# Short-convolution row shift moved from a DRAM round trip to SBUF-to-SBUF copies with a two-row carry

A Trainium2 kernel in raw Bass, reviewed for correctness before it was run.

## The reference

~~~python
import math
import jax, jax.numpy as jnp
from jax import lax
import numpy as np
D_MODEL = 1024
BATCH = 1
SEQ = 1024
DEPTH = 1
EPS = 1e-6
D_CONV = D_MODEL // 2
CONV_K = 3
HEAD_DIM = 64
N_HEADS = (D_MODEL // 2) // HEAD_DIM
N_KV_HEADS = 2
GQA_GROUP = N_HEADS // N_KV_HEADS
D_ATTN = N_HEADS * HEAD_DIM
D_KV = N_KV_HEADS * HEAD_DIM
WINDOW = 128
BLK = 128
D_MIX = D_CONV + D_ATTN
D_IN_PROJ = 3 * D_CONV + D_ATTN + 2 * D_KV
N_EXPERTS = 64
TOP_K = 8
N_GROUPS = 8
TOPK_GROUPS = 4
D_EXPERT = D_MODEL // 4
ROUTED_SCALE = 2.5
MOE_BLK = 128
kernel_name = "hymba_conv_swa_sink_alibi_moe_block"
def _alibi_slopes(n_heads):
    return np.array([2.0 ** (-8.0 * (h + 1) / n_heads) for h in range(n_heads)], dtype=np.float32)
def rms_norm(x, w):
    xf = x.astype(jnp.float32)
    y = xf * lax.rsqrt(jnp.mean(xf * xf, axis=-1, keepdims=True) + EPS)
    return (y * w.astype(jnp.float32)).astype(x.dtype)
def short_conv_mixer(b_gate, c_gate, h, conv_w):
    S = h.shape[1]
    u = c_gate * h
    u_pad = jnp.pad(u, ((0, 0), (CONV_K - 1, 0), (0, 0)))
    v = conv_w[0] * u_pad[:, 0:S]
    for k in range(1, CONV_K):
        v = v + conv_w[k] * u_pad[:, k:k + S]
    return b_gate * v
def sliding_window_attention(q, k, v, sinks):
    Bsz, S = q.shape[0], q.shape[1]
    nb = S // BLK
    qb = q.reshape(Bsz, nb, BLK, N_KV_HEADS, GQA_GROUP, HEAD_DIM)
    kb = k.reshape(Bsz, nb, BLK, N_KV_HEADS, HEAD_DIM)
    vb = v.reshape(Bsz, nb, BLK, N_KV_HEADS, HEAD_DIM)
    pad = ((0, 0), (1, 0), (0, 0), (0, 0), (0, 0))
    kk = jnp.concatenate([jnp.pad(kb, pad)[:, :-1], kb], axis=2)
    vv = jnp.concatenate([jnp.pad(vb, pad)[:, :-1], vb], axis=2)
    s = jnp.einsum('bnqhgd,bnkhd->bhgnqk', qb, kk,
                   preferred_element_type=jnp.float32) * (HEAD_DIM ** -0.5)
    qi = jnp.arange(BLK)[:, None]
    kj = jnp.arange(2 * BLK)[None, :]
    dist = qi - kj + BLK
    key_pos = jnp.arange(nb)[:, None, None] * BLK - BLK + kj[None]
    mask = (dist >= 0)[None] & (dist < WINDOW)[None] & (key_pos >= 0)
    slopes = jnp.asarray(_alibi_slopes(N_HEADS)).reshape(N_KV_HEADS, GQA_GROUP)
    bias = -slopes[:, :, None, None, None] * dist.astype(jnp.float32)[None, None, None]
    s = jnp.where(mask, s + bias, -jnp.inf)
    sink = jnp.broadcast_to(
        sinks.astype(jnp.float32).reshape(1, N_KV_HEADS, GQA_GROUP, 1, 1, 1),
        s.shape[:-1] + (1,))
    p = jax.nn.softmax(jnp.concatenate([s, sink], axis=-1), axis=-1)[..., :-1]
    o = jnp.einsum('bhgnqk,bnkhd->bnqhgd', p.astype(vv.dtype), vv)
    return o.reshape(Bsz, S, N_HEADS * HEAD_DIM)
def swiglu(x, w_gate, w_up, w_down):
    return (jax.nn.silu(x @ w_gate) * (x @ w_up)) @ w_down
def moe_ffn(xf, w_router, router_bias, w_eg, w_eu, w_ed, w_sg, w_su, w_sd):
    N, D = xf.shape
    scores = jax.nn.sigmoid(xf.astype(jnp.float32) @ w_router.astype(jnp.float32))
    biased = scores + router_bias.astype(jnp.float32)
    grp = biased.reshape(N, N_GROUPS, N_EXPERTS // N_GROUPS)
    grp_score = lax.top_k(grp, 2)[0].sum(-1)
    _, top_groups = lax.top_k(grp_score, TOPK_GROUPS)
    group_mask = jax.nn.one_hot(top_groups, N_GROUPS, dtype=jnp.float32).sum(1) > 0
    expert_mask = jnp.repeat(group_mask, N_EXPERTS // N_GROUPS, axis=1)
    _, top_idx = lax.top_k(jnp.where(expert_mask, biased, -jnp.inf), TOP_K)
    top_w = jnp.take_along_axis(scores, top_idx, axis=1)
    top_w = top_w / jnp.sum(top_w, axis=-1, keepdims=True) * ROUTED_SCALE
    A = N * TOP_K
    flat_e = top_idx.reshape(-1)
    flat_tok = jnp.repeat(jnp.arange(N, dtype=jnp.int32), TOP_K)
    flat_w = top_w.reshape(-1)
    order = jnp.argsort(flat_e)
    sorted_e = flat_e[order]
    counts = jnp.bincount(flat_e, length=N_EXPERTS)
    starts = jnp.cumsum(counts) - counts
    padded = (counts + MOE_BLK - 1) // MOE_BLK * MOE_BLK
    pad_end = jnp.cumsum(padded)
    pad_start = pad_end - padded
    dest = pad_start[sorted_e] + (jnp.arange(A) - starts[sorted_e])
    n_blocks = -(-A // MOE_BLK) + N_EXPERTS
    P = n_blocks * MOE_BLK
    buf_tok = jnp.full((P,), N, dtype=jnp.int32).at[dest].set(flat_tok[order])
    buf_w = jnp.zeros((P,), jnp.float32).at[dest].set(flat_w[order])
    block_e = jnp.clip(jnp.searchsorted(pad_end, jnp.arange(n_blocks) * MOE_BLK, side='right'),
                       0, N_EXPERTS - 1)
    x_pad = jnp.concatenate([xf, jnp.zeros((1, D), xf.dtype)], axis=0)
    def expert_block(args):
        tok, e = args
        xb = x_pad[tok]
        return swiglu(xb, w_eg[e], w_eu[e], w_ed[e])
    y = lax.map(expert_block, (buf_tok.reshape(n_blocks, MOE_BLK), block_e)).reshape(P, D)
    y = y * buf_w[:, None].astype(y.dtype)
    routed = jnp.zeros((N + 1, D), y.dtype).at[buf_tok].add(y)[:N]
    return routed + swiglu(xf, w_sg, w_su, w_sd)
def setup_inputs(seed: int = 0) -> dict:
    key = jax.random.key(seed)
    ks = jax.random.split(key, 20)
    f32 = jnp.float32
    nrm = lambda k, shape, scale: jax.random.normal(k, shape, f32) * scale
    gain = lambda k, shape: 1.0 + 0.02 * jax.random.normal(k, shape, f32)
    L = DEPTH
    return {
        "x": jax.random.normal(ks[0], (BATCH, SEQ, D_MODEL), f32),
        "mix_norm_w": gain(ks[1], (L, D_MODEL)),
        "w_in": nrm(ks[2], (L, D_MODEL, D_IN_PROJ), D_MODEL ** -0.5),
        "conv_w": nrm(ks[3], (L, CONV_K, D_CONV), CONV_K ** -0.5),
        "q_norm_w": gain(ks[4], (L, HEAD_DIM)),
        "k_norm_w": gain(ks[5], (L, HEAD_DIM)),
        "sinks": nrm(ks[6], (L, N_HEADS), 0.5),
        "conv_out_norm_w": gain(ks[7], (L, D_CONV)),
        "attn_out_norm_w": gain(ks[8], (L, D_ATTN)),
        "w_out": nrm(ks[9], (L, D_MIX, D_MODEL), D_MIX ** -0.5),
        "ffn_norm_w": gain(ks[10], (L, D_MODEL)),
        "w_router": nrm(ks[11], (L, D_MODEL, N_EXPERTS), D_MODEL ** -0.5),
        "router_bias": nrm(ks[12], (L, N_EXPERTS), 0.01),
        "w_exp_gate": nrm(ks[13], (L, N_EXPERTS, D_MODEL, D_EXPERT), D_MODEL ** -0.5),
        "w_exp_up": nrm(ks[14], (L, N_EXPERTS, D_MODEL, D_EXPERT), D_MODEL ** -0.5),
        "w_exp_down": nrm(ks[15], (L, N_EXPERTS, D_EXPERT, D_MODEL), D_EXPERT ** -0.5),
        "w_sh_gate": nrm(ks[16], (L, D_MODEL, D_EXPERT), D_MODEL ** -0.5),
        "w_sh_up": nrm(ks[17], (L, D_MODEL, D_EXPERT), D_MODEL ** -0.5),
        "w_sh_down": nrm(ks[18], (L, D_EXPERT, D_MODEL), D_EXPERT ** -0.5),
    }
def reference(x, mix_norm_w, w_in, conv_w, q_norm_w, k_norm_w, sinks, conv_out_norm_w,
              attn_out_norm_w, w_out, ffn_norm_w, w_router, router_bias, w_exp_gate,
              w_exp_up, w_exp_down, w_sh_gate, w_sh_up, w_sh_down):
    Bsz, S, D = x.shape
    for l in range(DEPTH):
        u = rms_norm(x, mix_norm_w[l])
        proj = u @ w_in[l]
        b_gate, c_gate, h, q, k, v = jnp.split(
            proj, np.cumsum([D_CONV, D_CONV, D_CONV, D_ATTN, D_KV]).tolist(), axis=-1)
        y_conv = short_conv_mixer(b_gate, c_gate, h, conv_w[l])
        q = rms_norm(q.reshape(Bsz, S, N_HEADS, HEAD_DIM), q_norm_w[l])
        k = rms_norm(k.reshape(Bsz, S, N_KV_HEADS, HEAD_DIM), k_norm_w[l])
        v = v.reshape(Bsz, S, N_KV_HEADS, HEAD_DIM)
        y_attn = sliding_window_attention(q, k, v, sinks[l])
        y_mix = jnp.concatenate([rms_norm(y_conv, conv_out_norm_w[l]),
                                 rms_norm(y_attn, attn_out_norm_w[l])], axis=-1)
        x = x + y_mix @ w_out[l]
        xn = rms_norm(x, ffn_norm_w[l]).reshape(Bsz * S, D)
        x = x + moe_ffn(xn, w_router[l], router_bias[l], w_exp_gate[l], w_exp_up[l],
                        w_exp_down[l], w_sh_gate[l], w_sh_up[l], w_sh_down[l]).reshape(Bsz, S, D)
    return x
_drawn_inputs = setup_inputs
def setup_inputs(seed=0):
    import zlib
    import numpy as np
    out = dict(_drawn_inputs(seed))
    spreads = {}
    factors = {}
    for name, (base, spread) in spreads.items():
        noise = np.random.default_rng([zlib.crc32(name.encode()), seed]).standard_normal(out[name].shape)
        drawn = base * np.exp(spread * noise) if base else spread * noise
        out[name] = __import__('jax').numpy.asarray(drawn.astype(out[name].dtype))
    for name, factor in factors.items():
        out[name] = (out[name] * factor).astype(out[name].dtype)
    return out
~~~

## The kernel before

This version passed the check below.

Parts that the change does not touch are left out, as marked.

~~~python
from contextlib import ExitStack
import concourse.bass as bass
from concourse import mybir
F32 = mybir.dt.float32
BF16 = mybir.dt.bfloat16
I32 = mybir.dt.int32
ALU = mybir.AluOpType
ACT = mybir.ActivationFunctionType
AX = mybir.AxisListType
P = 128
EPS = 1e-6
BIG = 1e30
SCALE_ROUTED = 2.5
class Tile:
    def __init__(self, t):
        self.t, self.par, self.buf, self.use = t, t % 2, (t + 1) % 3, t // 3 + 1
        self.rows = slice(t * P, (t + 1) * P)
def hymba_moe(nc, x, mix_norm_w, w_in, conv_w, q_norm_w, k_norm_w, sinks, conv_out_norm_w, attn_out_norm_w,
              w_out, ffn_norm_w, w_router, router_bias, w_exp_gate, w_exp_up, w_exp_down, w_sh_gate, w_sh_up,
              w_sh_down, out):
    S, D = x.shape[1], x.shape[2]
    DC = conv_w.shape[2]
    HD = q_norm_w.shape[1]
    NH = sinks.shape[1]
    DA = NH * HD
    DIN = w_in.shape[2]
    DKV = (DIN - 3 * DC - DA) // 2
    NKV = DKV // HD
    HP = NH // NKV
    NE = w_router.shape[2]
    FE = w_exp_gate.shape[3]
    NG, TOPG, TOPK = 8, 4, 8
    EG = NE // NG
    NT = S // P
    KT = D // P
    FT = FE // P
    assert NT == 8 and KT == 8 and NKV == 2 and DC == DA == 512 and FT == 2
    HB = P // 2
    JMAX = S * TOPK // P + NE // 2
    JT = JMAX + 6
    MIN_JOBS = S * TOPK // P
    NSLOT = 4
    NSH = NT
    SLOTW = 3 * KT * FE
    x2, out2 = x[0], out[0]
    mixw_d, convw_d = mix_norm_w[0], conv_w[0]
    with ExitStack() as ctx:
        def sb(name, shape, dt=F32):
            return ctx.enter_context(nc.sbuf_tensor(name, shape, dt))
        def sem(name):
            return ctx.enter_context(nc.semaphore(name))
        u_dram = nc.dram_tensor("u_dram", [S + 2, DC], F32).ap()
        xn_dram = nc.dram_tensor("xn_dram", [S, D], F32).ap()
        x1_dram = nc.dram_tensor("x1_dram", [S, D], F32).ap()
        table = nc.dram_tensor("slot_table", [NE * S, 2], F32).ap()
        psP = ctx.enter_context(nc.psum_tensor("psP", [P, 2, 512], F32))
        psT = ctx.enter_context(nc.psum_tensor("psT", [P, 8, 128], F32))
        psW = ctx.enter_context(nc.psum_tensor("psW", [P, 4, 512], F32))
        WIN = KT * DIN
        wts = sb("wts", [P, WIN + KT * D])
        w_in_sb = wts[:, 0:WIN].rearrange("p (k n) -> p k n", k=KT)
        w_out_sb = wts[:, WIN:WIN + KT * D].rearrange("p (k n) -> p k n", k=KT)
        assert WIN == 3 * SLOTW and KT * D >= SLOTW
        ident = sb("ident", [P, P])
        minus_half = sb("minus_half", [P, 16])
        ones_bf = sb("ones_bf", [P, P], BF16)
        tri_bf = sb("tri_bf", [P, P], BF16)
        upper_bf = sb("upper_bf", [NE, 2 * NE], BF16)
        gtri = sb("gtri", [P, NG, NG])
        bias = sb("bias", [P, NH, 2 * P])
        iota_j = sb("iota_j", [NE, 2 * JT])
        mixw = sb("mixw", [P, KT])
        outw = sb("outw", [P, KT])
        qw = sb("qw", [P, 1])
        kw = sb("kw", [P, 1])
        sink = sb("sink", [P, NH])
        convw = sb("convw", [P, 3, DC])
        ffnw = sb("ffnw", [P, D])
        rbias = sb("rbias", [P, NE])
        wr = sb("wr", [P, KT, NE])
        zrow = sb("zrow", [2, DC])
        one_col = sb("one_col", [P, 1])
        AREA = 14 * 1024
        area = sb("area", [P, AREA])
        at = [0]
        def cut(words):
            at[0] += words
            assert at[0] <= AREA
            return area[:, at[0] - words:at[0]]
        x_sb = cut(3 * D).rearrange("p (b n) -> p b n", b=3)
        s_sb = cut(NH * 2 * P).rearrange("p (h k) -> p h k", h=NH)
        pT = cut(NH * 2 * P).rearrange("p (h k) -> p h k", k=P)
        xn = cut(D)
        uT = cut(D).rearrange("p (k n) -> p k n", k=KT)
        yT = xnT = cut(D).rearrange("p (k n) -> p k n", k=KT)
        ys = cut(DC + DA)
        y_conv, y_attn = ys[:, 0:DC], ys[:, DC:DC + DA]
        c_sb, h_sb, b_sb, q_sb = cut(DC), cut(DC), cut(DC), cut(DA)
        u1, u2 = cut(DC), cut(DC)
        setup = pT.rearrange("p h k -> p (h k)")
        dist_i = setup[:, 0:2 * P].bitcast(I32)
        dist = setup[:, 2 * P:4 * P]
        far = setup[:, 4 * P:6 * P]
        far_b = setup[:, 6 * P:8 * P]
        iota_ji = setup[0:NE, 8 * P:8 * P + 2 * JT].bitcast(I32)
        eo_i = setup[:, 10 * P:10 * P + NE].bitcast(I32)
        kv_sb = sb("kv_sb", [P, 2, 2 * DKV])
        u_sb = c_sb
        kn = sb("kn", [P, DKV])
        qT = sb("qT", [P, HP, P])
# ... lines 111 to 153 left out
        GUW = KT * FE
# ... lines 155 to 180 left out
        s_wout_ld = sem("wout_ld")
        s_init_st = sem("init_st")
        s_u_st = sem("u_st")
        s_u_ld = sem("u_ld")
        s_xn_st = sem("xn_st")
        x1_st = [sem(f"x1_st{b}") for b in range(2)]
# ... lines 187 to 255 left out
        carried = {e.engine: sem(f"carried_{n}") for n, e in
                   (("sp", nc.sync), ("pool", nc.gpsimd), ("dve", nc.vector))}
        N_CONST = 11
        GROUPS = [("c", DC, DC), ("h", 2 * DC, DC), ("b", 0, DC), ("q", 3 * DC, DA), ("kv", 3 * DC + DA, 2 * DKV)]
        NGR = len(GROUPS)
        N_RT = NG + 17
        N_SL = 5
        CD = 13
        J_TAB = 3
        tiles = [Tile(t) for t in range(NT)]
        def front(step):
            for T in tiles:
                N = tiles[T.t + 1] if T.t + 1 < NT else None
                NN = tiles[T.t + 2] if T.t + 2 < NT else None
                step(T, N, NN, tiles[T.t - 1] if T.t else None)
        def routed_jobs(eng, c, jobs):
            pairs = eng.value_load(n_jobs[0:1, 2 + c:3 + c], min_val=MIN_JOBS // 2 - c, max_val=JMAX // 2)
            full = eng.value_load(n_jobs[0:1, 4 + c:5 + c], min_val=MIN_JOBS // 4 - c, max_val=JMAX // 4)
            with eng.Fori(0, full) as i:
                jobs(i * 2, (0, 1))
                jobs(i * 2 + 1, (0, 1))
            two = eng.alloc_register(f"two_{c}")
            eng.reg_load(two, n_jobs[0:1, 6 + c:7 + c])
            with eng.If_ne(two, 0):
                jobs(full * 2, (0, 1))
            one = eng.alloc_register(f"one_{c}")
            eng.reg_load(one, n_jobs[0:1, 8 + c:9 + c])
            with eng.If_ne(one, 0):
                jobs(pairs, (0,))
            return one
        def carry(eng):
            eng.sem_inc(carried[eng.engine], 1)
        def bc(ap, shape):
            return ap.to_broadcast(shape)
        block = ctx.enter_context(nc.Block())
        @block.sync
        def _(sp):
            def load_x(T):
                sp.dma_start(x_sb[:, T.buf], x2[T.rows, :]).then_inc(x_ld[T.buf], 16)
            load_x(tiles[0])
            for g, (_, c0, n) in enumerate(GROUPS):
                sp.dma_start(w_in_sb[:, :, c0:c0 + n], w_in[0].rearrange("(k p) n -> p k n", p=P)[:, :, c0:c0 + n]) \
                  .then_inc(win_ld[g], 16)
                if g == 2:
                    sp.wait_ge(s_const_pool, 15)
            load_x(tiles[1])
            sp.dma_start(w_out_sb, w_out[0].rearrange("(k p) n -> p k n", p=P)).then_inc(s_wout_ld, 16)
            load_x(tiles[2])
            sp.wait_ge(s_const_dve, 5)
            sp.dma_start(table.rearrange("(p q j) c -> p q (j c)", p=P, q=NE * S // (P * P)),
                         bc(tabT[:, 0:P, :].rearrange("p j c -> p (j c)").unsqueeze(1), [P, NE * S // (P * P), 2 * P])) \
              .then_inc(s_init_st, 16)
            sp.dma_start(u_dram[0:2, :], zrow[:, :]).then_inc(s_init_st, 16)
            sp.wait_ge(s_init_st, 32)
            def shift_u(T):
                sp.wait_ge(s_u_ready, T.t + 1)
                sp.dma_start(u_dram[T.t * P + 2:(T.t + 1) * P + 2, :], u_sb).then_inc(s_u_st, 16)
                sp.wait_ge(s_u_st, (T.t + 1) * 16)
                if T.t:
                    sp.wait_ge(s_conv, T.t * 6)
                sp.dma_start(u1, u_dram[T.t * P + 1:(T.t + 1) * P + 1, :]).then_inc(s_u_ld, 16)
                sp.dma_start(u2, u_dram[T.t * P:(T.t + 1) * P, :]).then_inc(s_u_ld, 16)
            shift_u(tiles[0])
            def step(T, N, NN, B):
                if B and NN:
                    sp.wait_ge(x1_st[B.par], (B.t // 2 + 1) * 16)
                    sp.wait_ge(s_xn_ready, T.t * 3)
                    load_x(NN)
                if N:
                    shift_u(N)
            front(step)
            def load_gu(slot, gate, up):
                w = wts[:, slot * SLOTW:slot * SLOTW + 2 * GUW]
                sp.dma_start(w[:, 0:GUW], gate.rearrange("(p k) f -> p (k f)", k=KT)).then_inc(gu_ld[slot], 16)
                sp.dma_start(w[:, GUW:2 * GUW], up.rearrange("(p k) f -> p (k f)", k=KT)).then_inc(gu_ld[slot], 16)
            def load_dn(slot, down):
                w = wts[:, slot * SLOTW + 2 * GUW:(slot + 1) * SLOTW]
                sp.dma_start(w, down.rearrange("(p k) f -> p (k f)", k=FT)).then_inc(dn_ld[slot], 16)
            def load_w(slot, gate, up, down):
                load_gu(slot, gate, up)
                load_dn(slot, down)
            sp.wait_ge(s_proj, NT * NGR)
            load_w(0, w_sh_gate[0], w_sh_up[0], w_sh_down[0])
            load_w(1, w_exp_gate[0, 0], w_exp_up[0, 0], w_exp_down[0, 0])
            load_w(2, w_exp_gate[0, 1], w_exp_up[0, 1], w_exp_down[0, 1])
            def shared_rows(j, par):
                sp.dma_start(xg[:, par], xn_dram[bass.ds(j * P, P), :]).then_inc(r_ld[par], 16)
            sp.wait_ge(s_x1_ready, NT)
            sp.wait_ge(s_xn_st, 16 * (NT - 1))
            sp.wait_ge(x1_st[0], 8 * NT)
            shared_rows(0, 0)
            shared_rows(1, 1)
            sp.wait_ge(s_xn_st, 16 * NT)
            sp.wait_ge(x1_st[1], 8 * NT)
            sp.wait_ge(s_pv, NT)
            load_w(3, w_exp_gate[0, 2], w_exp_up[0, 2], w_exp_down[0, 2])
            def shared_out(j, par):
                sp.wait_ge(s_y_ready, j + 1)
                sp.dma_start(out2[bass.ds(j * P, P), :], ysb[:, par]).then_inc(sh_st[par], 16)
            for j in range(NSH):
                if j + 2 < NSH:
                    sp.wait_ge(s_xg_t, j + 1)
                    shared_rows(j + 2, j % 2)
                if j >= 1:
                    shared_out(j - 1, (j - 1) % 2)
            def expert(w, e):
                return w[0, bass.ds(e, 1)].rearrange("a k f -> (a k) f")
            sp.wait_ge(s_down, NSH)
            load_w(0, w_exp_gate[0, 3], w_exp_up[0, 3], w_exp_down[0, 3])
            shared_out(NSH - 1, (NSH - 1) % 2)
            sp.wait_ge(s_n_jobs, 4)
            with sp.Fori(0, (NE - NSLOT) // NSLOT) as i:
                for k in range(NSLOT):
                    e = i * NSLOT + NSLOT + k
# ... lines 370 to 381 left out
        def _(pool):
# ... lines 383 to 389 left out
            nc.gpsimd.affine_select(out=ident[:, :], in_=ident[:, :], compare_op=ALU.not_equal, fill=1.0, base=0,
                                    pattern=[[-1, P]], channel_multiplier=1).then_inc(s_const_pool, 1)
            def rsqrt(out_, in_, n, sem_, before):
                pool.wait_ge(sem_, before)
                nc.gpsimd.tensor_tensor(out_, in_, minus_half[:, 0:n], ALU.pow).then_inc(sem_, 1)
            def rsqrt_x(T):
                rsqrt(st_x[:, 2:3], st_x[:, 1:2], 1, s_x_rms, T.t * 2 + 1)
            rsqrt_x(tiles[0])
            const(outw[:, 0:KT // 2], conv_out_norm_w[0].rearrange("(k p) -> p k", p=P))
            const(outw[:, KT // 2:KT], attn_out_norm_w[0].rearrange("(k p) -> p k", p=P))
            for h in range(NKV):
                const(qw[h * HD:(h + 1) * HD, :], q_norm_w[0].rearrange("(p a) -> p a", a=1))
                const(kw[h * HD:(h + 1) * HD, :], k_norm_w[0].rearrange("(p a) -> p a", a=1))
            const(sink[:, :], sinks[0].partition_broadcast(P))
            const(convw[:, :, :].rearrange("p k n -> p (k n)"), conv_w[0].rearrange("k n -> (k n)").partition_broadcast(P))
            const(ffnw[:, :], ffn_norm_w[0].partition_broadcast(P))
            const(rbias[:, :], router_bias[0].partition_broadcast(P))
            const(wr[:, :, :].rearrange("p k n -> p (k n)"), w_router[0].rearrange("(p k) n -> p (k n)", k=KT))
            nc.gpsimd.memset(ones_bf[:, :], 1.0).then_inc(s_const_pool, 1)
            nc.gpsimd.memset(tri_bf[:, :], 1.0).then_inc(s_const_pool, 1)
            nc.gpsimd.memset(upper_bf[:, :], 1.0).then_inc(s_const_pool, 1)
            nc.gpsimd.memset(gtri[:, :, :], 1.0).then_inc(s_const_pool, 1)
            pool.wait_ge(s_const_pool, 7)
            nc.gpsimd.affine_select(out=tri_bf[:, :], in_=tri_bf[:, :], compare_op=ALU.is_gt, fill=0.0, base=0,
                                    pattern=[[1, P]], channel_multiplier=-1).then_inc(s_const_pool, 1)
            nc.gpsimd.affine_select(out=upper_bf[:, 0:NE], in_=upper_bf[:, 0:NE], compare_op=ALU.is_gt, fill=0.0,
                                    base=0, pattern=[[1, NE]], channel_multiplier=-1).then_inc(s_const_pool, 1)
            nc.gpsimd.affine_select(out=upper_bf[:, NE:2 * NE], in_=upper_bf[:, NE:2 * NE], compare_op=ALU.is_ge,
                                    fill=0.0, base=0, pattern=[[1, NE]], channel_multiplier=-1) \
                .then_inc(s_const_pool, 1)
            nc.gpsimd.affine_select(out=gtri[:, :, :], in_=gtri[:, :, :], compare_op=ALU.is_gt, fill=0.0, base=0,
                                    pattern=[[1, NG], [-1, NG]], channel_multiplier=0).then_inc(s_const_pool, 1)
            nc.gpsimd.iota(dist_i, pattern=[[-P, 2], [-1, P]], base=P, channel_multiplier=1) \
                .then_inc(s_const_pool, 1)
            nc.gpsimd.iota(iota_ji, pattern=[[1, 2], [2, JT]], base=0, channel_multiplier=0).then_inc(s_const_pool, 1)
            nc.gpsimd.iota(eo_i, pattern=[[S, NE]], base=0, channel_multiplier=0).then_inc(s_const_pool, 1)
            nc.gpsimd.iota(tok_i[:, :, :], pattern=[[P, NT], [0, 8]], base=0, channel_multiplier=1) \
                .then_inc(s_const_pool, 1)
            def store(T):
                pool.wait_ge(s_xn_ready, (T.t + 1) * 3)
                pool.dma_start(xn_dram[T.rows, :], xn).then_inc(s_xn_st, 16)
                pool.dma_start(x1_dram[T.rows, :], x_sb[:, T.buf]).then_inc(x1_st[T.par], 16)
            def rsqrt_qk(T):
                rsqrt(st_q[:, 2, :], st_q[:, 1, :], NH + NKV, s_qk_norm, T.t * 8 + 5)
            def rsqrt_yc(T):
                rsqrt(st_y[:, 2, 0:1], st_y[:, 1, 0:1], 1, s_yc_rms, T.t * 2 + 1)
            def rsqrt_ya(T):
                rsqrt(st_y[:, 2, 1:2], st_y[:, 1, 1:2], 1, s_ya_rms, T.t * 2 + 1)
            def rsqrt_xn(T):
                rsqrt(st_n[:, 2:3], st_n[:, 1:2], 1, s_xn_ready, T.t * 3 + 1)
            def scatter_slots(t):
                if t == 0:
                    pool.wait_ge(s_init_st, 32)
                if t + 3 < NT:
                    pool.wait_ge(s_u_ld, 32 * (t + 4))
                pool.wait_ge(s_slots, N_SL * (t + 1))
                for j in range(8):
                    n = t * 8 + j
                    pool.indirect_dma_start(out=table[:, :],
                                            out_offset=bass.IndirectOffsetOnAxis(ap=slot_i[:, n:n + 1], axis=0),
                                            in_=pay[:, t, j, :], in_offset=None).then_inc(s_sc_tab, 16)
            rsqrt_qk(tiles[0])
            rsqrt_x(tiles[1])
            rsqrt_yc(tiles[0])
            def step(T, N, NN, B):
                if B:
                    rsqrt_xn(B)
                    store(B)
                if T.t >= 2:
                    scatter_slots(T.t - 2)
                rsqrt_ya(T)
                if N:
                    rsqrt_qk(N)
                if NN:
                    rsqrt_x(NN)
                if N:
                    rsqrt_yc(N)
            front(step)
            rsqrt_xn(tiles[-1])
            store(tiles[-1])
            scatter_slots(NT - 2)
            scatter_slots(NT - 1)
            pool.wait_ge(s_sc_tab, 16 * NT * 8)
            pool.wait_ge(s_jobrow, 4)
            for b in range(2):
                pool.indirect_dma_start(out=tabT[0:JMAX, b * HB:(b + 1) * HB, :].rearrange("p j c -> p (j c)"),
                                        out_offset=None, in_=table.rearrange("(r j) c -> r (j c)", j=HB),
                                        in_offset=bass.IndirectOffsetOnAxis(ap=jobrow_i[:, b:b + 1], axis=0),
                                        bounds_check=NE * S // HB - 1, oob_is_err=False).then_inc(s_jobs_ld, 16)
            def gather(j, par, copies):
                pool.wait_ge(s_xg_t, j - 1)
                nc.gpsimd.tensor_copy(gidx[:, par:par + 1], tab_i[:, bass.ds(j - NSH, 1)]).then_inc(s_idx_cp, 1)
                pool.wait_ge(s_idx_cp, copies + 1)
                carry(pool)
                pool.indirect_dma_start(out=xg[:, par], out_offset=None, in_=xn_dram[:, :],
                                        in_offset=bass.IndirectOffsetOnAxis(ap=gidx[:, par:par + 1], axis=0),
                                        bounds_check=S - 1, oob_is_err=False).then_inc(g_ld[par], 16)
            def scatter(j, par, copies):
                nc.gpsimd.tensor_copy(sidx[0][:, par:par + 1], tab_i[0:HB, bass.ds(j - NSH, 1)]).then_inc(s_idx_cp, 1)
                nc.gpsimd.tensor_copy(sidx[1][:, par:par + 1], tabB_i[:, bass.ds(j - NSH, 1)]).then_inc(s_idx_cp, 1)
                pool.wait_ge(s_idx_cp, copies + 2)
                pool.wait_ge(s_y_ready, j + 1)
                for b in range(2):
                    pool.wait_ge(sh_st[b], 8 * NSH)
                for b in range(2):
                    r = slice(b * HB, (b + 1) * HB)
                    pool.wait_ge(s_added[b], (j - NSH) * 16)
                    carry(pool)
                    pool.indirect_dma_start(out=(out2, x1_dram)[b][:, :],
                                            out_offset=bass.IndirectOffsetOnAxis(ap=sidx[b][:, par:par + 1], axis=0),
                                            in_=ysb[r, par], in_offset=None, bounds_check=S - 1,
                                            oob_is_err=False, compute_op=ALU.add).then_inc(s_added[b], 16)
# ... lines 502 to 528 left out
        def _(pe):
# ... lines 530 to 724 left out
            TL = tiles[-1]
# ... lines 726 to 775 left out
                    now = pe.value_load(ring_i[0:1, bass.ds(r + 1, 1)], min_val=1, max_val=NE)
                    gate_up_halves(r + NSH, k, (now % NSLOT) * SLOTW)
                    down_halves(r + NSH - 1, (was % NSLOT) * SLOTW)
                    t_job(r + NSH + 2, k, g_ld, i + 2)
                    t_h(r + NSH)
            routed_jobs(pe, 0, jobs)
            last = pe.value_load(ring_i[0:1, bass.ds(n, 1)], min_val=0, max_val=NE)
            down_halves(n + (NSH - 1), (last % NSLOT) * SLOTW)
        @block.scalar
        def _(act):
            A = nc.scalar.activation
            def x_square(T):
                act.wait_ge(x_ld[T.buf], T.use * 16)
                A(junk[:, :], x_sb[:, T.buf], ACT.Square, accum_out=st_x[:, 0:1]).then_inc(s_x_sq, 1)
            def read_group(T, g):
                name, _, n = GROUPS[g]
                bank = (NGR * T.t + g) % 2
                dst = {"c": c_sb, "h": h_sb, "b": b_sb, "q": q_sb}.get(name)
                if name == "kv":
                    dst = kv_sb[:, T.par, :]
                if g == 0:
                    act.wait_ge(s_x_rms, (T.t + 1) * 2)
                if T.t:
                    if name == "c":
                        act.wait_ge(s_conv, T.t * 6)
                        act.wait_ge(s_u_st, T.t * 16)
                    if name == "h":
                        act.wait_ge(s_u_ready, T.t)
                    if name == "b":
                        act.wait_ge(s_conv, T.t * 6)
                    if name in "qkv":
                        act.wait_ge(s_qk_norm, T.t * 8)
                    if name == "kv":
                        act.wait_ge(s_pv, T.t)
                act.wait_ge(s_proj, T.t * NGR + g + 1)
                A(dst, psP[:, bank, 0:n], ACT.Copy, scale=st_x[:, 2:3]).then_inc(s_proj_out, 1)
            def read_qk(T):
                act.wait_ge(s_tqk, T.t + 1)
                if T.t:
                    act.wait_ge(s_scores, T.t)
                A(qT.rearrange("p h n -> p (h n)"), psW[:, 0, :], ACT.Copy, scale=qw[:, 0:1]).then_inc(s_qkT, 1)
                A(kT[:, T.par, :], psP[:, (NGR * T.t + 4) % 2, 2 * P:3 * P], ACT.Copy, scale=kw[:, 0:1]).then_inc(s_qkT, 1)
            def exps(T, first):
                a = P if first else 0
                act.wait_ge(s_soft, (T.t + 1) * 5)
                for h in range(NH):
                    A(s_sb[:, h, a:2 * P], s_sb[:, h, a:2 * P], ACT.Exp, bias=st_s[:, 2, h:h + 1],
                      accum_out=st_s[:, 4, h:h + 1]).then_inc(s_exps, 1)
                A(st_s[:, 5, :], st_s[:, 3, :], ACT.Exp).then_inc(s_exps, 1)
            def read_p(T, first):
                act.wait_ge(s_pt, T.t + 1)
                if first:
                    act.wait_ge(s_init_st, 32)
                    act.wait_ge(s_const_dve, CD + 3 + NH)
                    A(pT[:, :, :].rearrange("p (h a) k -> p h a k", a=2)[:, :, 1, :],
                      psW[:, :, :].rearrange("p b (a c k) -> p (b a) c k", a=2, c=2)[:, :, 1, :], ACT.Copy) \
                        .then_inc(s_pT_ready, 1)
                else:
                    act.wait_ge(s_pv, T.t)
                    A(pT.rearrange("p h k -> p (h k)"), psW[:, :, :].rearrange("p b n -> p (b n)"), ACT.Copy) \
                        .then_inc(s_pT_ready, 1)
            def y_conv_square(T):
                act.wait_ge(s_conv, (T.t + 1) * 6)
                A(junk[:, 0:DC], y_conv, ACT.Square, accum_out=st_y[:, 0, 0:1]).then_inc(s_yc_sq, 1)
            def y_conv_scale(T):
                act.wait_ge(s_yc_rms, (T.t + 1) * 2)
                A(y_conv, y_conv, ACT.Copy, scale=st_y[:, 2, 0:1]).then_inc(s_yc_scaled, 1)
            def y_attn_square(T):
                act.wait_ge(s_o_norm, (T.t + 1) * 3)
                A(junk[:, DC:2 * DC], y_attn, ACT.Square, accum_out=st_y[:, 0, 1:2]).then_inc(s_ya_sq, 1)
            def y_attn_scale(T):
                act.wait_ge(s_ya_rms, (T.t + 1) * 2)
                A(y_attn, y_attn, ACT.Copy, scale=st_y[:, 2, 1:2]).then_inc(s_ya_scaled, 1)
            def x1_square(T):
                act.wait_ge(s_x1_ready, T.t + 1)
                A(junk[:, :], x_sb[:, T.buf], ACT.Square, accum_out=st_n[:, 0:1]).then_inc(s_x1_sq, 1)
            def read_xn(T):
                act.wait_ge(s_txn, T.t + 1)
                act.wait_ge(s_outproj, T.t + 1)
                A(xnT, psT[:, :, :], ACT.Copy).then_inc(s_xnT_ready, 1)
            def sigmoid(T):
                act.wait_ge(s_logits, T.t + 1)
                act.wait_ge(s_yT_ready, T.t + 1)
                A(sc[:, :], psW[:, 1, 0:NE], ACT.Sigmoid).then_inc(s_sigm, 1)
            def step(T, N, NN, B):
                first = B is None
                if B:
                    x1_square(B)
                if N:
                    read_group(N, 0)
                if first:
                    y_conv_square(T)
                    y_conv_scale(T)
                    read_group(N, 1)
                exps(T, first)
                if B and N:
                    read_group(N, 1)
                if B:
                    read_xn(B)
                if N:
                    read_group(N, 2)
                read_p(T, first)
                y_attn_square(T)
                if B:
                    sigmoid(B)
# ... lines 881 to 897 left out
            TL = tiles[-1]
# ... lines 899 to 934 left out
                    read_y(j - 1, 1 - k, False)
                    read_h(j)
            one = routed_jobs(act, 1, jobs)
            with act.If_ne(one, 0):
                read_y(n_less_2 + (NSH + 1), 0, False)
            with act.If_eq(one, 0):
                read_y(n_less_2 + (NSH + 1), 1, False)
        @block.vector
        def _(dve):
            V = nc.vector
            def mean_eps(tmp, src, n, sem_):
                V.tensor_scalar(tmp, src, 1.0 / n, EPS, ALU.mult, ALU.add).then_inc(sem_, 1)
            def constants():
                dve.wait_ge(s_const_pool, 15)
                V.memset(one_col[:, :], 1.0).then_inc(s_const_dve, 1)
                V.memset(zrow[:, :], 0.0).then_inc(s_const_dve, 1)
                V.memset(msum[:, 0, :], 0.0).then_inc(s_const_dve, 1)
                V.memset(tabT[:, :, 0], float(S)).then_inc(s_const_dve, 1)
                V.memset(tabT[:, :, 1], 0.0).then_inc(s_const_dve, 1)
                V.tensor_copy(iota_j[:, :], iota_ji).then_inc(s_const_dve, 1)
                V.memset(eo_bf[:, :], 0.0).then_inc(s_const_dve, 1)
                dve.wait_ge(s_const_dve, 7)
                V.tensor_copy(eo_bf[0:1, :], eo_i[0:1, :]).then_inc(s_const_dve, 1)
                V.tensor_scalar(iota_p[:, 0:1], tok_i[:, 0, 0:1], 2.0, None, ALU.mult).then_inc(s_const_dve, 1)
                V.tensor_scalar(iota_p[:, 1:2], tok_i[:, 0, 0:1], 2.0, 1.0, ALU.mult, ALU.add).then_inc(s_const_dve, 1)
                V.memset(nb2[:, 0:1], 1.0).then_inc(s_const_dve, 1)
                V.tensor_copy(pay[:, :, :, 0], tok_i[:, :, :]).then_inc(s_const_dve, 1)
                V.tensor_copy(dist, dist_i).then_inc(s_const_dve, 1)
                dve.wait_ge(s_const_dve, CD)
                V.tensor_scalar(far, dist, 0.0, -BIG, ALU.is_lt, ALU.mult).then_inc(s_const_dve, 1)
                V.tensor_scalar(far_b, dist, float(P), -BIG, ALU.is_ge, ALU.mult).then_inc(s_const_dve, 1)
                dve.wait_ge(s_const_dve, CD + 2)
                V.tensor_tensor(far, far, far_b, ALU.add).then_inc(s_const_dve, 1)
                dve.wait_ge(s_const_dve, CD + 3)
                for h in range(NH):
                    V.scalar_tensor_tensor(out=bias[:, h, :], in0=dist, scalar=-(2.0 ** (-8.0 * (h + 1) / NH)),
                                           in1=far, op0=ALU.mult, op1=ALU.add).then_inc(s_const_dve, 1)
                dve.wait_ge(s_const_dve, CD + 3 + NH)
                dve.wait_ge(s_const_ld, 16 * N_CONST)
            def x_rms(T):
                dve.wait_ge(s_x_sq, T.t + 1)
                mean_eps(st_x[:, 1:2], st_x[:, 0:1], D, s_x_rms)
            def read_uT(T):
                dve.wait_ge(s_tx, T.t + 1)
                if T.t:
                    dve.wait_ge(s_proj, T.t * NGR)
                V.tensor_tensor(uT, psT[:, :, :], bc(mixw[:, :].unsqueeze(2), [P, KT, P]), ALU.mult) \
                 .then_inc(s_uT_ready, 1)
            def u_mul(T):
                dve.wait_ge(s_proj_out, T.t * NGR + 2)
                V.tensor_tensor(u_sb, c_sb, h_sb, ALU.mult).then_inc(s_u_ready, 1)
            def conv(T):
                dve.wait_ge(s_u_ld, (T.t + 1) * 32)
                dve.wait_ge(s_u_ready, T.t + 1)
                b = T.t * 6
                V.tensor_tensor(u2, u2, convw[:, 0, :], ALU.mult).then_inc(s_conv, 1)
                V.tensor_tensor(u1, u1, convw[:, 1, :], ALU.mult).then_inc(s_conv, 1)
                dve.wait_ge(s_conv, b + 2)
                V.tensor_tensor(u2, u2, u1, ALU.add).then_inc(s_conv, 1)
                dve.wait_ge(s_conv, b + 3)
                V.tensor_tensor(u1, u_sb, convw[:, 2, :], ALU.mult).then_inc(s_conv, 1)
                dve.wait_ge(s_conv, b + 4)
                V.tensor_tensor(u2, u2, u1, ALU.add).then_inc(s_conv, 1)
            def conv_gate(T):
                dve.wait_ge(s_conv, T.t * 6 + 5)
                dve.wait_ge(s_proj_out, T.t * NGR + 3)
                if T.t:
                    dve.wait_ge(s_ty, T.t)
                V.tensor_tensor(y_conv, u2, b_sb, ALU.mult).then_inc(s_conv, 1)
            def y_conv_rms(T):
                dve.wait_ge(s_yc_sq, T.t + 1)
                mean_eps(st_y[:, 1, 0:1], st_y[:, 0, 0:1], DC, s_yc_rms)
            def qk_norm(T):
                k = kv_sb[:, T.par, 0:DKV]
                b = T.t * 8
                dve.wait_ge(s_proj_out, T.t * NGR + NGR)
                if T.t:
                    dve.wait_ge(s_tqk, T.t)
                V.tensor_tensor(dsq[:, :], q_sb, q_sb, ALU.mult).then_inc(s_qk_norm, 1)
                dve.wait_ge(s_qk_norm, b + 1)
                V.tensor_reduce(st_q[:, 0, 0:NH], dsq[:, :].rearrange("p (h d) -> p h d", h=NH), AX.X, ALU.add) \
                 .then_inc(s_qk_norm, 1)
                dve.wait_ge(s_qk_norm, b + 2)
                V.tensor_tensor(dsq[:, 0:DKV], k, k, ALU.mult).then_inc(s_qk_norm, 1)
                dve.wait_ge(s_qk_norm, b + 3)
                V.tensor_reduce(st_q[:, 0, NH:NH + NKV], dsq[:, 0:DKV].rearrange("p (h d) -> p h d", h=NKV), AX.X,
                                ALU.add).then_inc(s_qk_norm, 1)
                dve.wait_ge(s_qk_norm, b + 4)
                mean_eps(st_q[:, 1, :], st_q[:, 0, :], HD, s_qk_norm)
                dve.wait_ge(s_qk_norm, b + 6)
                V.tensor_tensor(qn.rearrange("p (h v d) -> p v h d", h=HP, v=NKV),
                                q_sb.rearrange("p (v h d) -> p v h d", h=HP, v=NKV),
                                bc(st_q[:, 2, 0:NH].rearrange("p (v h) -> p v h", v=NKV).unsqueeze(3),
                                   [P, NKV, HP, HD]), ALU.mult).then_inc(s_qk_norm, 1)
                V.tensor_tensor(kn[:, :].rearrange("p (h d) -> p h d", h=NKV), k.rearrange("p (h d) -> p h d", h=NKV),
                                bc(st_q[:, 2, NH:NH + NKV].unsqueeze(2), [P, NKV, HD]), ALU.mult) \
                 .then_inc(s_qk_norm, 1)
            def soft_a(T, first):
                a = P if first else 0
                dve.wait_ge(s_scores, T.t + 1)
                if not first:
                    dve.wait_ge(s_pt, T.t)
                V.scalar_tensor_tensor(out=s_sb[:, :, a:2 * P],
                                       in0=psW[:, :, :].rearrange("p b (c k) -> p (b c) k", c=2)[:, :, a:2 * P],
                                       scalar=float(HD) ** -0.5, in1=bias[:, :, a:2 * P], op0=ALU.mult,
# ... lines 1040 to 1199 left out
            TL = tiles[-1]
# ... lines 1201 to 1314 left out
_INS = ["x", "mix_norm_w", "w_in", "conv_w", "q_norm_w", "k_norm_w", "sinks", "conv_out_norm_w", "attn_out_norm_w",
        "w_out", "ffn_norm_w", "w_router", "router_bias", "w_exp_gate", "w_exp_up", "w_exp_down", "w_sh_gate",
        "w_sh_up", "w_sh_down"]
def kernel(**inputs):
# ... lines 1319 to 1324 left out
    for name in _INS:
        a = _np.ascontiguousarray(inputs[name])
        arrays[f"in_{name}_dram"] = a
        args.append(nc.dram_tensor(f"in_{name}_dram", a.shape, _mybir.dt.from_np(a.dtype), kind="ExternalInput").ap())
    shape = inputs["x"].shape
    args.append(nc.dram_tensor("out_0_dram", shape, _mybir.dt.from_np(_np.dtype("float32")),
                               kind="ExternalOutput").ap())
    hymba_moe(nc, *args)
    r = _run(nc, [arrays], core_ids=[0])
    return r.results[0]["out_0_dram"]
~~~

## The change

The causal three-tap convolution needs `u` shifted by one and by two rows. Instead of storing each tile to `u_dram` and loading two offset views back, the SP queue copies shifted rows of `u_sb` directly into `u1` and `u2`. `zrow` starts at zero and then carries the last two rows of each tile to the next. This removes a DRAM buffer and a store-then-load latency per tile, and the semaphore thresholds are rescaled to four loads per tile.

~~~diff
--- before.py
+++ after.py
@@ -48,9 +48,8 @@
         def sb(name, shape, dt=F32):
             return ctx.enter_context(nc.sbuf_tensor(name, shape, dt))
         def sem(name):
             return ctx.enter_context(nc.semaphore(name))
-        u_dram = nc.dram_tensor("u_dram", [S + 2, DC], F32).ap()
         xn_dram = nc.dram_tensor("xn_dram", [S, D], F32).ap()
         x1_dram = nc.dram_tensor("x1_dram", [S, D], F32).ap()
         table = nc.dram_tensor("slot_table", [NE * S, 2], F32).ap()
         psP = ctx.enter_context(nc.psum_tensor("psP", [P, 2, 512], F32))
@@ -304,18 +303,19 @@
             sp.wait_ge(s_const_dve, 5)
             sp.dma_start(table.rearrange("(p q j) c -> p q (j c)", p=P, q=NE * S // (P * P)),
                          bc(tabT[:, 0:P, :].rearrange("p j c -> p (j c)").unsqueeze(1), [P, NE * S // (P * P), 2 * P])) \
               .then_inc(s_init_st, 16)
-            sp.dma_start(u_dram[0:2, :], zrow[:, :]).then_inc(s_init_st, 16)
-            sp.wait_ge(s_init_st, 32)
             def shift_u(T):
                 sp.wait_ge(s_u_ready, T.t + 1)
-                sp.dma_start(u_dram[T.t * P + 2:(T.t + 1) * P + 2, :], u_sb).then_inc(s_u_st, 16)
-                sp.wait_ge(s_u_st, (T.t + 1) * 16)
                 if T.t:
                     sp.wait_ge(s_conv, T.t * 6)
-                sp.dma_start(u1, u_dram[T.t * P + 1:(T.t + 1) * P + 1, :]).then_inc(s_u_ld, 16)
-                sp.dma_start(u2, u_dram[T.t * P:(T.t + 1) * P, :]).then_inc(s_u_ld, 16)
+                    sp.wait_ge(s_u_st, T.t * 16)
+                sp.dma_start(u1[1:P, :], u_sb[0:P - 1, :]).then_inc(s_u_ld, 16)
+                sp.dma_start(u2[2:P, :], u_sb[0:P - 2, :]).then_inc(s_u_ld, 16)
+                sp.dma_start(u1[0:1, :], zrow[1:2, :]).then_inc(s_u_ld, 16)
+                sp.dma_start(u2[0:2, :], zrow[:, :]).then_inc(s_u_ld, 16)
+                sp.wait_ge(s_u_ld, (T.t + 1) * 64)
+                sp.dma_start(zrow[:, :], u_sb[P - 2:P, :]).then_inc(s_u_st, 16)
             shift_u(tiles[0])
             def step(T, N, NN, B):
                 if B and NN:
                     sp.wait_ge(x1_st[B.par], (B.t // 2 + 1) * 16)
@@ -438,11 +438,11 @@
             def rsqrt_xn(T):
                 rsqrt(st_n[:, 2:3], st_n[:, 1:2], 1, s_xn_ready, T.t * 3 + 1)
             def scatter_slots(t):
                 if t == 0:
-                    pool.wait_ge(s_init_st, 32)
+                    pool.wait_ge(s_init_st, 16)
                 if t + 3 < NT:
-                    pool.wait_ge(s_u_ld, 32 * (t + 4))
+                    pool.wait_ge(s_u_ld, 64 * (t + 4))
                 pool.wait_ge(s_slots, N_SL * (t + 1))
                 for j in range(8):
                     n = t * 8 + j
                     pool.indirect_dma_start(out=table[:, :],
@@ -824,9 +824,9 @@
                 A(st_s[:, 5, :], st_s[:, 3, :], ACT.Exp).then_inc(s_exps, 1)
             def read_p(T, first):
                 act.wait_ge(s_pt, T.t + 1)
                 if first:
-                    act.wait_ge(s_init_st, 32)
+                    act.wait_ge(s_init_st, 16)
                     act.wait_ge(s_const_dve, CD + 3 + NH)
                     A(pT[:, :, :].rearrange("p (h a) k -> p h a k", a=2)[:, :, 1, :],
                       psW[:, :, :].rearrange("p b (a c k) -> p (b a) c k", a=2, c=2)[:, :, 1, :], ACT.Copy) \
                         .then_inc(s_pT_ready, 1)
@@ -983,9 +983,9 @@
             def u_mul(T):
                 dve.wait_ge(s_proj_out, T.t * NGR + 2)
                 V.tensor_tensor(u_sb, c_sb, h_sb, ALU.mult).then_inc(s_u_ready, 1)
             def conv(T):
-                dve.wait_ge(s_u_ld, (T.t + 1) * 32)
+                dve.wait_ge(s_u_ld, (T.t + 1) * 64)
                 dve.wait_ge(s_u_ready, T.t + 1)
                 b = T.t * 6
                 V.tensor_tensor(u2, u2, convw[:, 0, :], ALU.mult).then_inc(s_conv, 1)
                 V.tensor_tensor(u1, u1, convw[:, 1, :], ALU.mult).then_inc(s_conv, 1)
~~~

## The check

The check is the build for the chip, then a run in the instruction-level simulator with its race detector on. The run must end, and the outputs must be finite and agree with the reference within bounds. The ways it can end:

A. it passes
B. a data race: two accesses to the same memory (SBUF, PSUM or DRAM) that nothing orders, a PSUM bank conflict among them
C. a semaphore race: a wait that different increments can meet, or an increment or clear that is not ordered with a wait and can change what the wait sees
D. deadlock or hang: instructions wait on each other for ever, whether the build finds the cycle, the simulator stops, or the run times out
E. NaN or inf turns up in an output or on the way
F. wrong values: finite, but they differ from the reference by more than the check allows
G. a read of memory that was never written or still holds another tile's data, or an access out of bounds
H. the build refuses the kernel: no space, an operand or instruction that the hardware rules do not allow, or a check of the builder such as low-precision accumulation
I. the chip stops the program with an error

## The review, before the run

**Values.** The old layout had `u_dram[r+2] = u[r]`, so `u1[i] = u[i-1]` and `u2[i] = u[i-2]`. The new copies give `u1[1:P] = u_sb[0:P-1]` and `u2[2:P] = u_sb[0:P-2]`. With `zrow` holding previous rows 126 and 127, `u1[0] = zrow[1]` and `u2[0:2] = zrow` are right. For tile 0, `zrow` is zero: its memset is the second of the five increments behind `sp.wait_ge(s_const_dve, 5)`. Shapes and dtypes match, and `u1`/`u2` are fully written (127+1 and 126+2 rows). A 127-row copy may run on a single DMA engine, which costs only speed.

**`s_u_ld`.** There are four DMAs of 16 per tile, 512 in total. `conv` waits for `(T.t + 1) * 64`. `scatter_slots` waits for `64 * (t + 4)`, at most 512. SP itself waits for 64 per tile before the next round, so no later increment can stand in for a missing one.

**`s_init_st`.** One DMA is left, giving 16, and both visible waits became 16. SP no longer waits on it, but the Pool scatter into `table` and the ACT write of `pT` wait for it directly. A wait for 32 in the parts left out would hang; none is visible.

**`zrow`, tile to tile.** The carry write follows `sp.wait_ge(s_u_ld, (T.t + 1) * 64)`, so both reads of the old rows have landed. The next reads follow `sp.wait_ge(s_u_st, T.t * 16)`. Safe.

**`u1`, `u2`.** These are rewritten only after `sp.wait_ge(s_conv, T.t * 6)`, which covers the in-place multiplies and `conv_gate`. Safe.

**`u_sb`, which is `c_sb`, tiles 0 to 6.** ACT overwrites it for tile T after `s_conv >= T.t * 6` and `s_u_st >= T.t * 16`. The carry is issued after the shift loads complete, so `s_u_st` covers all three reads of `u_sb`. Safe.

**Deadlock.** `s_u_st` for tile T-1 needs that tile's `u` and its shift loads, the previous `conv_gate` and the previous carry, behind SP's older waits on `x1_st` and `s_xn_ready`. None of these needs the ACT read of tile T. No new cycle.

**The last tile.** This place deserves the least trust. `shift_u(tiles[7])` also issues `sp.dma_start(zrow[:, :], u_sb[P - 2:P, :])`, raising `s_u_st` to 128. The ACT waits on `s_u_st` stop at 7 * 16 = 112. SP's own waits stop at 112 too, because that wait now stands at the start of the next tile's shift. Before the change, `sp.wait_ge(s_u_st, (T.t + 1) * 16)` collected all eight. Now no visible wait on `s_u_st` observes the end of the last carry's read of `c_sb`.

The front cuts fill `area` exactly: 3072 + 2048 + 2048 + 4 * 1024 + 4 * 512 + 2 * 512 = 14336. `c_sb` occupies words 11264 to 11775. The common `area` with its `cut` offset looks made for a second set of buffers in the expert phase. SP waits for `s_x1_ready` = NT before its first `xg` load, far more than the source rows need. That suggests `xg` or its neighbours sit on front buffers dead by then.

A later write to `c_sb` partitions 126 and 127 could then be unordered with the carry's read. The Trainium skill, "DMA: Bandwidth & Descriptors", says DMAs through one engine are not ordered and only the full completion count shows the data has moved. The existing code agrees, with separate semaphores for loads on one queue (`win_ld[g]`, `x_ld[T.buf]`). In time the copy finishes long before the expert phase, so values would be right, but a happens-before detector might report it.

The doubt is whether an expert-phase buffer really covers `c_sb`, since those lines are not shown. If none does, the stray carry is harmless and the version passes.

Chances: A 0.34, B 0.53, C 0.02, D 0.05, E 0.01, F 0.02, G 0.01, H 0.01, I 0.01.

Forecast: B

## The result

The version failed with a semaphore race.

~~~text
SemaphoreRace: The program ends on core 0 but no engine of the core is ordered after these semaphore increments. Wait for each on core 0 before the program ends (a plain Pool drain also waits for Pool's own DMAs):
  semaphore $106 u_st: SP (I-148) (incremented it to 128)
~~~

## The repair

A later version passed the same check. Against the failing version:

~~~diff
--- before.py
+++ after.py
@@ -308,19 +308,20 @@
                 sp.wait_ge(s_u_ready, T.t + 1)
                 if T.t:
                     sp.wait_ge(s_conv, T.t * 6)
                     sp.wait_ge(s_u_st, T.t * 16)
                 sp.dma_start(u1[1:P, :], u_sb[0:P - 1, :]).then_inc(s_u_ld, 16)
                 sp.dma_start(u2[2:P, :], u_sb[0:P - 2, :]).then_inc(s_u_ld, 16)
                 sp.dma_start(u1[0:1, :], zrow[1:2, :]).then_inc(s_u_ld, 16)
                 sp.dma_start(u2[0:2, :], zrow[:, :]).then_inc(s_u_ld, 16)
                 sp.wait_ge(s_u_ld, (T.t + 1) * 64)
-                sp.dma_start(zrow[:, :], u_sb[P - 2:P, :]).then_inc(s_u_st, 16)
+                if T.t + 1 < NT:
+                    sp.dma_start(zrow[:, :], u_sb[P - 2:P, :]).then_inc(s_u_st, 16)
             shift_u(tiles[0])
             def step(T, N, NN, B):
                 if B and NN:
                     sp.wait_ge(x1_st[B.par], (B.t // 2 + 1) * 16)
                     sp.wait_ge(s_xn_ready, T.t * 3)
                     load_x(NN)
                 if N:
                     shift_u(N)
             front(step)
~~~

## Why

**The fault.** `shift_u` ends every tile with the carry:

`sp.dma_start(zrow[:, :], u_sb[P - 2:P, :]).then_inc(s_u_st, 16)`

It is called once for `tiles[0]`, and once from `step` for each `N`, which is tiles 1 to 7. That makes eight carries and 8 * 16 = 128 on `s_u_st`.

The waits on `s_u_st` in the lines shown stop one carry short.

- SP waits `sp.wait_ge(s_u_st, T.t * 16)` under `if T.t:`, before the next tile's copies. The values are 16 to 112.
- ACT waits `act.wait_ge(s_u_st, T.t * 16)` in `read_group` for group "c", also under `if T.t:`. Its highest value is 7 * 16 = 112.

Each carry is therefore observed by the following tile. Tile 7 has no following tile, so the increment from 112 to 128 has no waiter.

The tool says this exactly: `semaphore $106 u_st: SP (I-148) (incremented it to 128)`, with no engine of the core ordered after it when the program ends. SP issues the DMA and runs on. Issuing a DMA does not order SP after its completion.

**How the change brought it in.** The old `shift_u` waited `sp.wait_ge(s_u_st, (T.t + 1) * 16)` straight after the store. For tile 7 that is 128, so the old code drained the last increment. The change moved the wait to the start of the next tile and lowered it to `T.t * 16`. It still issued a DMA that raises `s_u_st` on every tile, now the carry in place of the store.

The other semaphores whose counts changed are drained. SP waits `(T.t + 1) * 64` on `s_u_ld`, which reaches 512 of 512. `s_init_st` totals 16, and the Pool and ACT waits ask for 16. The message names no semaphore but `u_st`.

**The repair.** The one functional line is `if T.t + 1 < NT:`, with the carry indented under it. Seven carries remain, the total is 112, and SP's wait before tile 7's copies asks for 112. The lines around it are unchanged context.

This is a cure, not a silencing. In the lines shown, `zrow` is read only by the shift copies, and after tile 7 there are none, so the eighth carry produced data that nobody used. Removing it takes away the unobserved increment and also the late read of `u_sb`.

Keeping the carry and adding `sp.wait_ge(s_u_st, NT * 16)` later on SP would also order the increment. That is not run, and it would keep a useless DMA.

**What is not settled.** The evidence does not show whether the late read of `c_sb` was also a data race with an expert-phase buffer. The tool reported only the semaphore, and the repair removes the late read as well.

## On a chip

Probably only the checker objects in practice: the carry is a tiny copy issued before the whole expert phase, and in the lines shown nothing reads `zrow` after it. Nothing orders its increment before the end of the program, though, so a late increment could still land there, and the DMA page of the Trainium skill wants a DMA semaphore to be 0 at its first use. This rests on the code and that page; no chip run is shown.

## The review in hindsight

The review found the right instruction and the right numbers: `s_u_st` goes to 128, and the visible waits stop at 112. It even noted that the old wait "collected all eight".

It then chose B and gave C only 0.02. The step that went wrong is "If none does, the stray carry is harmless and the version passes." That assumed an unobserved completion matters only through the memory the DMA touches. A DMA's increment that no wait covers by the program's end, nor a plain Pool drain for Pool's own DMAs, is class C by itself, and it needs no overlapping buffer.

The count already made was enough to put C first: eight increments of 16, a highest wait of 112, and no later wait in the lines shown. Instead the forecast rested on a guess about which buffers share `area` with `c_sb`, which the lines printed could not confirm.

## What to carry to other kernels

When a wait moves from just after a DMA to just before the next trip's use, the last trip's DMA loses that waiter. For every DMA semaphore, compare the total of its increments with the highest value any engine waits for; where the two do not meet before the program ends, some engine should still be ordered after the remaining increments in another way, for instance, as the tool message notes, by a plain Pool drain for Pool's own DMAs. If the last trip's transfer has no consumer, skip it rather than leave it unobserved.
